# A change to a kernel

A Trainium2 kernel in Tile. Each change is traced through the code before it is run; then its result is given, and at the end why.

## The inputs

From the reference program:

~~~python
D_MODEL = 1024
BATCH = 1
SEQ = 512
DEPTH = 2
N_MIXERS = 2
RMS_EPS = 1e-6
GM_CHUNK = 128
GM_WIDTH = 2 * D_MODEL
GM_GROUPS = 8
GM_GROUP_DIM = GM_WIDTH // GM_GROUPS
RET_QK_DIM = 256
RET_HEADS = D_MODEL // RET_QK_DIM
RET_V_DIM = 2 * D_MODEL // RET_HEADS
RET_CHUNK = 128
ROPE_BASE = 10000.0
D_FF = 4 * D_MODEL
N_A = (DEPTH + 1) // 2
N_B = DEPTH // 2
kernel_name = "hybrid_gmlp_retention_trunk"
_drawn_inputs = setup_inputs
def setup_inputs(seed: int = 0) -> dict:
    key = jax.random.key(seed)
    ks = jax.random.split(key, 16)
    f32 = jnp.float32
    nrm = lambda k, shape, scale: jax.random.normal(k, shape, f32) * scale
    return {
        "x": nrm(ks[0], (BATCH, SEQ, D_MODEL), 1.0),
        "norm_mix_g": 1.0 + nrm(ks[1], (DEPTH, D_MODEL), 0.02),
        "norm_ffn_g": 1.0 + nrm(ks[2], (DEPTH, D_MODEL), 0.02),
        "a_w_in": nrm(ks[3], (N_A, D_MODEL, 2 * GM_WIDTH), D_MODEL ** -0.5),
        "a_b_in": nrm(ks[4], (N_A, 2 * GM_WIDTH), 0.02),
        "a_v_norm_g": 1.0 + nrm(ks[5], (N_A, GM_WIDTH), 0.02),
        "a_w_s": nrm(ks[6], (N_A, GM_GROUPS, GM_CHUNK, GM_CHUNK), GM_CHUNK ** -0.5),
        "a_b_s": 1.0 + nrm(ks[7], (N_A, GM_GROUPS, GM_CHUNK), 0.02),
        "a_w_out": nrm(ks[8], (N_A, GM_WIDTH, D_MODEL), GM_WIDTH ** -0.5),
        "b_w_in": nrm(ks[9], (N_B, D_MODEL, 2 * RET_HEADS * (RET_QK_DIM + RET_V_DIM)), D_MODEL ** -0.5),
        "b_head_norm_g": 1.0 + nrm(ks[10], (N_B, RET_HEADS * RET_V_DIM), 0.02),
        "b_w_out": nrm(ks[11], (N_B, RET_HEADS * RET_V_DIM, D_MODEL), (RET_HEADS * RET_V_DIM) ** -0.5),
        "mlp_w1": nrm(ks[12], (DEPTH, D_MODEL, D_FF), D_MODEL ** -0.5),
        "mlp_w2": nrm(ks[13], (DEPTH, D_FF, D_MODEL), D_FF ** -0.5),
        "final_norm_g": 1.0 + nrm(ks[14], (D_MODEL,), 0.02),
    }
def setup_inputs(seed=0):
    import zlib
    import numpy as np
    out = dict(_drawn_inputs(seed))
    spreads = {}
    factors = {'a_b_in': 2.947,
     'a_v_norm_g': 16.573,
     'a_b_s': 18.127,
     'b_head_norm_g': 147.601,
     'final_norm_g': 23.462,
     'norm_ffn_g': 4.578}
    for name, (base, spread) in spreads.items():
        noise = np.random.default_rng([zlib.crc32(name.encode()), seed]).standard_normal(out[name].shape)
        drawn = base * np.exp(spread * noise) if base else spread * noise
        out[name] = __import__('jax').numpy.asarray(drawn.astype(out[name].dtype))
    for name, factor in factors.items():
        out[name] = (out[name] * factor).astype(out[name].dtype)
    return out
~~~

## The kernel

This version passes the check below. Parts that the changes do not touch are left out, as marked.

~~~python
from contextlib import ExitStack
import numpy as np
import concourse.bass as bass
import concourse.tile as tile
from concourse import mybir
from concourse.masks import make_identity
from concourse._compat import with_exitstack
F32 = mybir.dt.float32
F32R = mybir.dt.float32r
I32 = mybir.dt.int32
AF = mybir.ActivationFunctionType
ALU = mybir.AluOpType
PSUM = bass.MemoryType.PSUM
P = 128
T = 512
D = 1024
KD = D // P
NT = T // P
FF = 4096
GW = 2048
H = 4
DK = 256
DV = 512
EPS = 1e-6
class Raw:
    def __init__(self, src, parts=1, adds=(), over=None):
        self.src, self.parts, self.tile, self.done = src, parts, None, 0
        self.adds, self.over, self.next, self.slot, self.split, self.uses = adds, over, None, None, 0, 0
        if over is not None:
            over.next = self
    def free(self):
        return self.split >= self.uses and (self.next is None or self.next.free())
class Piece:
    def __init__(self, raw, view, shape, raws=(), make=None, over=None):
        self.raws, self.view, self.shape = [raw, *raws], view, shape
        self.make, self.over = make, over
        self.src = self.hi = self.lo = None
def pieces_f(w, rows, cols):
    out = []
    for c in range(cols[0], cols[1], 256):
        raw = Raw(w[rows[0] : rows[1], c : c + 256].rearrange("(k p) n -> p k n", p=P))
        for i in range(2):
            out.append(Piece(raw, (slice(None), slice(None), slice(i * P, (i + 1) * P)), [P, 8, P]))
    return out
def pieces_t(w, rows, cols, parts=1):
    out = []
    for r in range(rows[0], rows[1], 512):
        raw = Raw(w[r : r + 512, cols[0] : cols[1]].rearrange("(k p) n -> p k n", p=P), parts)
        for i in range(2):
            out.append(Piece(raw, (slice(None), slice(2 * i, 2 * i + 2), slice(None)), [P, 2, 512]))
    return out
def pieces_o(w, rows, cols):
    out = []
    for c in range(cols[0], cols[1], 512):
        raw = Raw(w[rows[0] : rows[1], c : c + 512].rearrange("(k p) n -> p k n", p=P))
        for i in range(2):
            out.append(Piece(raw, (slice(None), slice(None), slice(i * 256, (i + 1) * 256)), [P, 4, 256]))
    return out
@with_exitstack
def trunk(ctx, tc, x, norm_mix_g, norm_ffn_g, a_w_in, a_b_in, a_v_norm_g, a_w_s, a_b_s, a_w_out,
# ... lines 61 to 63 left out
    keep = ctx.enter_context(tc.tile_pool(name="keep", bufs=1))
    wts = ctx.enter_context(tc.tile_pool(name="wts", bufs=3))
    bigp = ctx.enter_context(tc.tile_pool(name="bigp", bufs=17))
    work = ctx.enter_context(tc.tile_pool(name="work", bufs=2))
    psum = ctx.enter_context(tc.tile_pool(name="psum", bufs=6, space=PSUM))
    LOOK = 3
    extra = []
    def big(shape, dt, name):
        return bigp.tile(shape, dt, tag="big", name=name)
    def tmp(name, tag, bufs=2):
        return work.tile([P, T], F32, tag=tag, name=name, bufs=bufs)
    def zt(name):
        return tmp(name, "z", 4)
    def acc(name):
        return psum.tile([P, 512], F32, tag="acc", name=name, bufs=6)
    def mis(name):
        return psum.tile([P, 512], F32, tag="mis", name=name, bufs=2)
    def f32(ap):
        return ap.bitcast(F32)
    ident = keep.tile([P, P], F32, name="ident")
    onesr = keep.tile([P, P], F32R, name="onesr")
    rows = keep.tile([P, P], F32, name="rows")
    rows2 = keep.tile([16, P], F32, name="rows2")
    gT = keep.tile([P, 80], F32, name="gT")
    wide = keep.tile([P, D], F32, name="wide")
    rbc, r2bc = wide[:, 0:T], wide[:, T:D]
    r4 = keep.tile([P, NT], F32, name="r4")
    rh4 = keep.tile([P, NT], F32, name="rh4")
    ssqv = keep.tile([P, NT, 4], F32, name="ssqv")
    rs4 = keep.tile([P, NT], F32, name="rs4")
    ssf = keep.tile([P, NT, 2], F32, name="ssf")
    ms0 = keep.tile([P, NT], F32, name="ms0")
    mhalf = keep.tile([P, NT], F32, name="mhalf")
    keep.tile([P, 336], F32, name="fill")
# ... lines 98 to 112 left out
    nc.scalar.copy(out=onesr, in_=rows)
    MIX, FFN, VG, HG, BU = 0, 16, 32, 48, 64
    order, steps, raws, pending = [], [], [], []
    pos = {"raw": 0, "piece": 0, "low": 0, "done": 0}
    def load_part(r):
        s = r.src.shape[1] // r.parts
        i = r.done
        nc.sync.dma_start(out=r.tile[:, i * s : (i + 1) * s, :], in_=r.src[:, i * s : (i + 1) * s, :])
        r.done += 1
    def place(r):
# ... lines 123 to 126 left out
        if used.count("own") < 2:
            r.slot = "own"
            return wts.tile(shape, F32, tag="raw", name=name, bufs=2)
# ... lines 130 to 151 left out
    def prep_tiles(i):
        p = order[i]
        p.hi = wts.tile(p.shape, F32R, tag="wH", name=f"wH{i}", bufs=4)
        p.lo = wts.tile(p.shape, F32R, tag="wL", name=f"wL{i}", bufs=3)
    def prep(upto, low=None):
        low = upto if low is None else low
        while pos["piece"] < min(upto, len(order)):
            p = order[pos["piece"]]
            if p.over is not None:
                lower(order.index(p.over) + 1)
            while any(raws.index(r) >= pos["raw"] for r in p.raws):
                load_raws()
                if any(raws.index(r) >= pos["raw"] for r in p.raws):
                    lower(pos["low"] + 1)
            prep_tiles(pos["piece"])
            p.src = p.make() if p.make else p.raws[0].tile[p.view]
            nc.scalar.copy(out=p.hi, in_=p.src)
            pos["piece"] += 1
        lower(low)
    def lower(low):
        while pos["low"] < min(low, len(order)):
            p = order[pos["low"]]
            nc.vector.tensor_sub(out=p.lo, in0=p.src, in1=f32(p.hi))
            for r in p.raws:
                r.split += 1
            pos["low"] += 1
            load_raws()
    def launch(g):
        if next(g, "end") != "end":
            pending.append(g)
    def advance():
        for g in list(pending):
            if next(g, "end") == "end":
                pending.remove(g)
    def flush():
        while pending:
            advance()
    def refill():
        n = pos["done"]
        prep(n + (LOOK if n >= 4 else 1), n + (LOOK - 1 if n >= 4 else 1))
    def step(fn, *ps):
        for p in ps:
            order.append(p)
            raws.extend(r for r in p.raws if r not in raws)
            for r in p.raws:
                r.uses += 1
        steps.append((fn, ps))
    def do(fn):
        step(lambda: fn())
    def mm3(ps, ah, al, bh, bl, start, stop, resumed=False):
        for i, (a, b) in enumerate(((ah, bh), (ah, bl), (al, bh))):
            nc.tensor.matmul(ps, lhsT=a, rhs=b, start=start and i == 0, stop=stop and i == 2, skip_group_check=resumed)
    state = {}
    def norm_chunk(k, gcol):
        norm_split(k, gcol)
        squares(k, gcol)
    def fresh_h(k):
        if k % 4 == 0:
            for h, n in ((hH, "hH"), (hL, "hL")):
                t = big([P, 4, T], F32R, f"{n}{k}")
                h[k : k + 4] = [t[:, i, :] for i in range(4)]
    def norm_split(k, gcol):
        fresh_h(k)
        g = gT[:, gcol + k : gcol + k + 1]
        nc.vector.tensor_scalar_mul(hH[k], xT[k], g)
        nc.vector.scalar_tensor_tensor(out=hL[k], in0=xT[k], scalar=g, in1=f32(hH[k]), op0=ALU.mult, op1=ALU.subtract)
    def squares(k, gcol):
        if k == 0:
            state["ssq"] = tmp(f"ssq{gcol}", "ssq", 1)
            nc.scalar.activation(state["ssq"], xT[k], AF.Square)
        else:
            sq = tmp(f"sq{gcol}_{k}", "sq")
            nc.scalar.activation(sq, xT[k], AF.Square)
            nc.gpsimd.tensor_tensor(out=state["ssq"], in0=state["ssq"], in1=sq, op=ALU.add)
    def rsqrt(dst, a, n):
        nc.gpsimd.tensor_tensor(out=dst, in0=a, in1=mhalf[:, 0:n], op=ALU.pow)
    def over_tokens(v):
        return v.unsqueeze(2).broadcast_to([P, NT, P])
    def by_token(v):
        return v.rearrange("p (n j) -> p n j", j=P)
    diag_mask = ident.unsqueeze(1).broadcast_to([P, NT, P])
    def split(src, name, low=nc.vector):
        tag = "uz" if src.shape[1] == T else "small"
        hi, lo = [work.tile(list(src.shape), F32R, tag=tag, name=f"{name}_{i}", bufs=2) for i in range(2)]
        nc.scalar.copy(out=hi, in_=src)
        low.tensor_tensor(out=lo, in0=src, in1=f32(hi), op=ALU.subtract)
        return hi, lo
    def stats(ssq, dst, scale, name):
        hi, lo = split(ssq, f"st_{name}", nc.gpsimd)
        yield
        ps = mis(f"st_{name}")
        nc.tensor.matmul(ps, lhsT=onesr, rhs=hi, start=True, stop=False)
        nc.tensor.matmul(ps, lhsT=onesr, rhs=lo, start=False, stop=True)
        own = tmp(f"own_{name}", "uz")
        a = work.tile([P, NT], F32, tag="ms", name=f"ms_{name}", bufs=2)
        nc.vector.tensor_tensor(out=by_token(own), in0=by_token(ps), in1=diag_mask, op=ALU.mult)
        nc.vector.tensor_reduce(out=a, in_=by_token(own), op=ALU.add, axis=mybir.AxisListType.X)
        nc.vector.tensor_scalar(out=a, in0=a, scalar1=scale, scalar2=EPS, op0=ALU.mult, op1=ALU.add)
        rsqrt(dst, a, NT)
        yield
    def spread(src, dst, name):
        d = []
        for part in split(src, f"sp_{name}"):
            dg = work.tile([P, T], F32R, tag="uz", name=f"dg{len(d)}_{name}", bufs=2)
            nc.vector.tensor_tensor(out=by_token(dg), in0=diag_mask, in1=over_tokens(f32(part)), op=ALU.mult)
            d.append(dg)
        yield
        ps = mis(f"bc_{name}")
        nc.tensor.matmul(ps, lhsT=onesr, rhs=d[0], start=True, stop=False)
        nc.tensor.matmul(ps, lhsT=onesr, rhs=d[1], start=False, stop=True)
        nc.scalar.copy(out=dst, in_=ps)
    def norm(name, wide=True, square=False):
        yield from stats(state["ssq"], r4, 1.0 / D, name)
        if wide:
            yield from spread(r4, rbc, name)
            if square:
                nc.scalar.activation(r2bc, rbc, AF.Square)
    def mm_f(p, ps, bH, bL, ks, last):
        for k in ks:
            mm3(ps, p.hi[:, k, :], p.lo[:, k, :], bH[k], bL[k], k == 0, k == last)
    def mm_o(p, t, ps, bH, bL):
        ts = slice(t * P, (t + 1) * P)
        for k in range(4):
            mm3(ps, p.hi[:, k, ts], p.lo[:, k, ts], bH[:, k, :], bL[:, k, :], k == 0, k == 3)
    def feat(p, bufs, evac, name, behind=None, bank=acc):
        def run(p):
            ps = bank(name)
            mm_f(p, ps, *bufs(), range(8), 7)
            advance()
            refill()
            if behind:
                behind()
            launch(evac(ps))
        step(run, p)
    def feat_late(p, q, bufs, evacs, name, cut, behind=None):
        def run(p, q):
            pa, pb = acc(f"{name}a"), acc(f"{name}b")
            flush()
            for ks in (range(cut), range(cut, 8)):
                for r, ps in ((p, pa), (q, pb)):
                    mm_f(r, ps, *bufs(), ks, 7)
            advance()
            refill()
            if behind:
                behind()
            launch(evacs[0](pa))
            launch(evacs[1](pb))
        step(run, p, q)
    def tokens(plist, bufs, evac, name, behind=None, last=None, banks=(acc,) * 4):
        accs = {}
        behind = behind or {}
        def one(i):
            def run(p):
                if i == 0:
                    for n in range(NT):
                        accs[n] = banks[n](f"{name}_{n}")
                aH, aL = bufs()
                for n in range(NT):
                    s = slice(n * P, (n + 1) * P)
                    for k in range(2):
                        kk = 2 * i + k
                        mm3(accs[n], aH[kk][:, s], aL[kk][:, s], p.hi[:, k, :], p.lo[:, k, :], kk == 0, kk == 7)
                advance()
                refill()
                if i in behind:
                    behind[i]()
                if i == 3:
                    for n in range(NT):
                        launch(evac(n, accs[n]))
            return run
        for i, p in enumerate(plist[:2] if last else plist):
            step(one(i), p)
        if last:
            step(lambda *ps: last(bufs, accs, evac, *ps), *plist[2:])
    def hs():
        return hH, hL
    win = a_w_in[0]
# ... lines 329 to 331 left out
    def load_x(b, h=None):
        s = slice(0, 256) if h is None else slice(h * P, (h + 1) * P)
        nc.sync.dma_start(out=xr2[b // 2][:, b % 2, :, s], in_=xb[:, :, b * 256 + s.start : b * 256 + s.stop])
    def load_a():
        bx["v"] = big([P, GW], F32, "bvb")
        nc.sync.dma_start(out=bx["v"], in_=a_b_in[0, GW : 2 * GW].partition_broadcast(P))
        bx["ws"] = big([P, 2, 8, P], F32, "ws")
        nc.sync.dma_start(out=bx["ws"][:, 0], in_=a_w_s[0].rearrange("g t s -> t g s"))
    def columns(src, lo, hi):
        n = hi - lo
        ps = mis(f"g_t{lo}")
        nc.tensor.transpose(ps[:, 0:n], src[0:n, :], ident[0:n, 0:n])
        nc.vector.tensor_copy(gT[:, lo:hi], ps[:, 0:n])
    def x_chunk(k, first=None):
        ps = (mis, acc)[k // 2 % 2](f"xt{k}")
        for n in range(NT):
# ... lines 348 to 359 left out
    def ws_prep():
        w = bx["ws"]
        for i in range(2):
            ps = mis(f"wst{i}")
            for g in range(4):
                nc.tensor.transpose(ps[:, g * P : (g + 1) * P], w[:, 0, 4 * i + g, :], ident)
            nc.scalar.copy(out=w[:, 1, 4 * i : 4 * i + 4, :], in_=ps.rearrange("p (g t) -> p g t", t=P))
        nc.gpsimd.affine_select(out=w[:, 1], in_=w[:, 1], pattern=[[0, 8], [1, P]], compare_op=ALU.is_ge, fill=0.0, base=0, channel_multiplier=-1)
        bsh = bx["bs"] = w[:, 0]
        nc.sync.dma_start(out=bsh, in_=a_b_s[0].partition_broadcast(P))
    def evac_v(j):
        def ev(n, ps):
            if n == 0:
                v_raw[j] = big([P, NT, 512], F32, f"v{j}")
            z, v = zt(f"vz{j}_{n}"), v_raw[j][:, n, :]
            nc.vector.scalar_tensor_tensor(out=z, in0=ps, scalar=r4[:, n : n + 1], in1=bx["v"][:, j * 512 : (j + 1) * 512], op0=ALU.mult, op1=ALU.add)
            nc.scalar.activation(v, z, AF.Gelu_apprx_tanh)
            nc.scalar.activation(z, v, AF.Square, accum_out=ssqv[:, n, j : j + 1])
            return iter(())
        return ev
    def v_stats():
        s = work.tile([P, NT], F32, tag="ms", name="ssv", bufs=2)
        a = work.tile([P, NT], F32, tag="ms2", name="msv", bufs=1)
        nc.vector.tensor_reduce(out=s, in_=ssqv, op=ALU.add, axis=mybir.AxisListType.X)
        nc.vector.tensor_scalar(out=a, in0=s, scalar1=1.0 / GW, scalar2=EPS, op0=ALU.mult, op1=ALU.add)
        rsqrt(rs4, a, NT)
        v_scale(0)
    def v_scale(j):
        for n in range(NT):
            v = v_raw[j][:, n, :]
            nc.scalar.activation(v, v, AF.Copy, scale=rs4[:, n : n + 1])
    def evac_u(f):
        def ev(ps):
            j, c = f // 4, f % 4
            if c == 0:
                gu[j] = big([P, 4, T], F32, f"gu{j}")
            z = zt(f"uz{f}")
            nc.vector.tensor_mul(z, ps, rbc)
            nc.scalar.activation(gu[j][:, c, :], z, AF.Gelu_apprx_tanh, bias=gT[:, BU + f : BU + f + 1])
            return iter(())
        return ev
    def gate(f):
        j, c, g = f // 4, f % 4, f // 2
        ps = mis(f"sg{f}")
# ... lines 404 to 423 left out
        launch(gen())
    def evac_x(gcol=None, scaled=False):
        def ev(i, ps):
            if scaled:
                t = tmp(f"xs{i}", "uz")
                nc.vector.tensor_mul(t, ps, r2bc)
                nc.vector.tensor_add(xT[i], xT[i], t)
            else:
                nc.vector.tensor_add(xT[i], xT[i], ps)
            if gcol is not None:
                norm_chunk(i, gcol)
        return ev
    def out_piece(p, i, h, name, gcol=None, between=None, behind=None, act=None, bank=acc, scaled=False):
        ev = evac_x(gcol, scaled)
        hi, lo = act or (yH, yL)
        def run(p):
            for t in range(2):
                ps = bank(f"{name}{h}_{i}{t}")
                mm_o(p, t, ps, hi[h], lo[h])
                if t == 1:
                    advance()
                    refill()
                    if behind:
                        behind()
                elif between:
                    between()
                ev(2 * i + t, ps)
        step(run, p)
    def nxt(g, times=1):
        return lambda: [next(g, None) for _ in range(times)]
    nrm = norm("mix0")
    vl = [pieces_t(win, (0, D), (GW + 512 * j, GW + 512 * (j + 1)), parts=4 if j == 0 else 1) for j in range(4)]
    accs0 = {}
    def two_chunks(i):
        prep(i + 2)
        for k in (2 * i + 2, 2 * i + 3):
            x_chunk(k)
        for k in (2 * i, 2 * i + 1):
            squares(k, MIX)
    def first_chunk(k):
        p = order[0]
        x_chunk(k, [lambda: nc.scalar.copy(out=p.hi[:, k, :], in_=p.raws[0].tile[:, k, :]),
                    lambda: nc.vector.tensor_sub(out=p.lo[:, k, :], in0=p.raws[0].tile[:, k, :], in1=f32(p.hi[:, k, :]))])
    def v0(i):
        def run(p):
            if i == 0:
                for n in range(NT):
                    accs0[n] = acc(f"v0_{n}")
            if i in (1, 2):
                two_chunks(i)
            for k in range(2):
                kk = 2 * i + k
                if i == 0 and k == 1:
                    two_chunks(0)
                if i == 3:
                    prep(5 + k)
                    if k == 0:
                        squares(6, MIX)
                        squares(7, MIX)
                    else:
                        next(nrm)
                wh, wl = p.hi[:, k, :], p.lo[:, k, :]
                for j, (h, w) in enumerate(((hH, wh), (hH, wl), (hL, wh))):
                    if kk == 0 and j == 1:
                        first_chunk(1)
                    for n in range(NT):
                        nc.tensor.matmul(accs0[n], lhsT=h[kk][:, n * P : (n + 1) * P], rhs=w, start=kk == 0 and j == 0, stop=kk == 7 and j == 2)
                if i == 2 and k == 0:
                    columns(rows, 16, 80)
            if i == 3:
                next(nrm)
                for n in range(NT):
                    launch(evac_v(0)(n, accs0[n]))
                next(nrm)
        return run
    for i, p in enumerate(vl[0]):
        step(v0(i), p)
    tokens(vl[1], hs, evac_v(1), "v1", banks=(acc, acc, mis, mis))
    tokens(vl[2], hs, evac_v(2), "v2", {0: nxt(nrm), 1: ws_prep})
    tokens(vl[3], hs, evac_v(3), "v3")
    ul = [pieces_f(win, (0, D), (512 * j, 512 * (j + 1))) for j in range(4)]
    ol = [pieces_o(a_w_out[0], (512 * j, 512 * (j + 1)), (0, D)) for j in range(4)]
    def U(j, i, f=None):
        feat(ul[j][i], hs, evac_u(4 * j + i), f"u{j}_{i}", (lambda: gate(f)) if f is not None else None)
    def O(j, i, f=None):
        out_piece(ol[j][i], i, j, "o", FFN if j == 3 else None, behind=(lambda: gate(f)) if f is not None else None)
    do(advance)
    U(0, 0)
# ... lines 512 to 535 left out
    for i in range(4):
        O(2, i, 13 + i if i < 3 else None)
    do(flush)
    for i in range(4):
        O(3, i)
    aH, aL, aF, tok = {}, {}, {}, {}
    def evac_n(l, q, i):
        def ev(ps):
# ... lines 544 to 547 left out
            if ("rbc", l) in state:
                r = zt(f"r{i}")
                nc.vector.scalar_tensor_tensor(out=r, in0=ps, scalar=0.0, in1=rbc, op0=ALU.max, op1=ALU.mult)
                nc.scalar.activation(a, r, AF.Square)
                return
            nc.scalar.activation(a, ps, AF.Relu)
            while ("rbc", l) not in state:
                yield
            nc.vector.tensor_mul(a, a, rbc)
# ... lines 557 to 559 left out
    def split_a(l, i):
        b = 6 + i // 4
        if i % 4 == 0:
            aH[b] = big([P, 4, T], F32R, f"aH{l}_{i}")
            aL[b] = big([P, 4, T], F32R, f"aL{l}_{i}")
        h, lo, a = aH[b][:, i % 4, :], aL[b][:, i % 4, :], aF[b][:, i % 4, :]
        nc.scalar.copy(out=h, in_=a)
        nc.vector.tensor_sub(out=lo, in0=a, in1=f32(h))
    def last_acts():
        return tuple([d[j][:, c, :] for j in (6, 7) for c in range(4)] for d in (aH, aL))
    def seven(w, row, col, a, dst, name, plan=range(7), behind={}):
        def part(i, j):
            r, c = row + 512 * i, col + 512 * j
            return w[r : r + 512, c : c + 512].rearrange("(k p) n -> p k n", p=P)
        t1 = Raw(part(0, 0), adds=[part(0, 1)])
        t2 = Raw(part(1, 1), adds=[part(1, 1)], over=t1)
        t4 = Raw(part(1, 0), adds=[part(1, 0)], over=t2)
        wraws = [Raw(part(0, 0)), t1, Raw(part(1, 0)), t2, Raw(part(1, 1)), Raw(part(0, 1), adds=[part(1, 1)]), t4]
        pl = [[Piece(r, (slice(None), slice(2 * i, 2 * i + 2), slice(None)), [P, 2, 512]) for i in range(2)] for r in wraws]
        parts, banks = {}, {}
        BANK = "acbacaa"
        FIRST = (0, 1, 2)
        OUT = [((0, 0), ALU.add), ((1, 1), ALU.add), ((0, 0), ALU.add), ((0, 1), ALU.subtract), ((0, 1), ALU.add), ((1, 1), ALU.subtract), ((1, 0), ALU.add)]
        def one(s, i):
            then = dict(zip(plan, plan[1:])).get(s)
            def run(p):
                bk = BANK[s]
                if i == 0 and s in FIRST:
                    banks[bk] = [acc(f"sm{name}{bk}{t}") for t in range(2)]
                for t in range(2):
                    for k in range(2):
                        kk = 2 * i + k
                        mm3(banks[bk][t], *parts[s](kk, t), p.hi[:, k, :], p.lo[:, k, :], s in FIRST and kk == 0, kk == 3, True)
                advance()
                refill()
                if i == 0 and then is not None:
                    parts[then] = a(then)
                if (s, i) in behind:
                    behind[s, i]()
                if i == 1:
                    (m, n), op = OUT[s]
                    for t in range(2):
                        v = dst[n][:, 2 * m + t, :]
                        if (n, m) in fresh:
                            nc.scalar.activation(v, banks[bk][t], AF.Copy, scale=1.0 if op == ALU.add else -1.0)
                        else:
                            nc.vector.tensor_tensor(out=v, in0=v, in1=banks[bk][t], op=op)
                    fresh.discard((n, m))
            return run
        def begin():
            parts[plan[0]] = a(plan[0])
        return t1, begin, [lambda s=s: [step(one(s, i), pl[s][i]) for i in range(2)] for s in plan]
    lo_t, hi_t = slice(0, T // 2), slice(T // 2, T)
    def half(v):
        return v.rearrange("p (k t) -> p k t", t=T // 2)
    def side_split(sp):
        return lambda k, t: tuple(sp[:, j, k, t * P : (t + 1) * P] for j in range(2))
    def side_acts(b, name):
        sums = {}
        def block(h, ts, c):
            return aF[b + h][:, 2 * c : 2 * c + 2, ts]
        def src(s, c):
            if s in (0, 2, 6):
                return block(*((0, lo_t), None, (1, lo_t), None, None, None, (1, hi_t))[s], c)
            if s == 1:
                sums["s", c] = half(tmp(f"sa{name}{c}", "uz"))
                nc.vector.tensor_sub(out=sums["s", c], in0=block(0, hi_t, c), in1=block(1, hi_t, c))
            elif s == 3:
                nc.vector.tensor_sub(out=sums["s", c], in0=sums["s", c], in1=block(0, lo_t, c))
            elif s == 4:
                nc.vector.tensor_add(out=sums["s", c], in0=sums["s", c], in1=block(1, lo_t, c))
            else:
                sums["d", c] = half(tmp(f"sd{name}{c}", "sq"))
                nc.vector.tensor_sub(out=sums["d", c], in0=block(0, lo_t, c), in1=block(0, hi_t, c))
                return sums["d", c]
            return sums["s", c]
        def make(s):
            sp = big([P, 2, 4, T // 2], F32R, f"sp{name}{s}")
            for c in range(2):
                v = src(s, c)
                hi, lo = sp[:, 0, 2 * c : 2 * c + 2, :], sp[:, 1, 2 * c : 2 * c + 2, :]
                nc.scalar.copy(out=hi, in_=v)
                nc.vector.tensor_sub(out=lo, in0=v, in1=f32(hi))
            return side_split(sp)
        return make
    def side_h(gcol, name):
        sums = {}
        def g(k):
            return gT[:, gcol + k : gcol + k + 1]
        def scaled(c, k0, ts):
            t = half(sums["all"][:, 2 + c, :])
            for i in range(2):
                k = k0 + 2 * c + i
                nc.scalar.activation(t[:, i, :], xT[k][:, ts], AF.Copy, scale=g(k))
            return t
        def combine(out, c, k0, ts, t):
            for i in range(2):
                k = k0 + 2 * c + i
                nc.vector.scalar_tensor_tensor(out=out[:, i, :], in0=xT[k][:, ts], scalar=g(k), in1=t[:, i, :], op0=ALU.mult, op1=ALU.subtract)
        def make(s):
            if s in (0, 2, 6):
                k0, t0 = ((0, 0), None, (4, 0), None, None, None, (4, 2))[s]
                return lambda k, t: tuple(v[k0 + k][:, (t0 + t) * P : (t0 + t + 1) * P] for v in (hH, hL))
            sp = big([P, 2, 4, T // 2], F32R, f"sp{name}{s}")
            for c in range(2):
                hi, lo = sp[:, 0, 2 * c : 2 * c + 2, :], sp[:, 1, 2 * c : 2 * c + 2, :]
                if s == 1:
                    if c == 0:
                        sums["all"] = big([P, 4, T], F32, f"sa{name}")
                    v = half(sums["all"][:, c, :])
                    combine(v, c, 0, hi_t, scaled(c, 4, hi_t))
                elif s == 5:
                    v = scaled(c, 0, hi_t)
                    combine(v, c, 0, lo_t, v)
                else:
                    v = half(sums["all"][:, c, :])
                    combine(v, c, 0 if s == 3 else 4, lo_t, v)
                if s == 3:
                    nc.scalar.activation(hi, v, AF.Copy, scale=-1.0)
                    nc.vector.scalar_tensor_tensor(out=lo, in0=v, scalar=-1.0, in1=f32(hi), op0=ALU.mult, op1=ALU.subtract)
                else:
                    nc.scalar.copy(out=hi, in_=v)
                    nc.vector.tensor_sub(out=lo, in0=v, in1=f32(hi))
            return side_split(sp)
        return make
    fresh = set()
    def dense(l, hooks):
        pl = pieces_f(mlp_w1[l], (0, D), (0, 1024))
        do(lambda: extra.append(big([P, 2048], F32, f"more{l}")))
        feat_late(pl[0], pl[1], hs, (evac_n(l, 0, 0), evac_n(l, 0, 1)), f"up{l}0", 7)
        for i in range(2, 8):
            feat(pl[i], hs, evac_n(l, 0, i), f"up{l}0_{i}", hooks.get(i))
        for q in range(3):
            pl = pieces_f(mlp_w1[l], (0, D), (1024 * (q + 1), 1024 * (q + 2)))
            _, first, products = seven(mlp_w2[l], 1024 * q, 0, side_acts(2 * q, f"{l}{q}"), tok, f"{l}{q}", (0, 1, 2, 3, 5, 4, 6) if q == 2 else range(7))
            do(first)
            i = j = 0
            for what in "upupupupuupuupp" if q == 2 else "upupupupupupupu":
                if what == "p":
                    products[j]()
                    j += 1
                    if q == 2 and j == 7:
                        do(lambda: [split_a(l, i) for i in range(4, 8)])
                else:
                    feat(pl[i], hs, evac_n(l, q + 1, i), f"up{l}{q + 1}_{i}", bank=mis)
                    i += 1
                    if q == 2 and i == 8:
                        do(lambda: [split_a(l, i) for i in range(4)])
        do(lambda: extra.clear())
    def got_rbc(l, g):
        next(g, None)
        state["rbc", l] = True
    nrm_f0 = norm("ffn0")
    def tok0():
        for c in range(2):
            tok[c] = big([P, NT, 512], F32, f"ytok{c}")
        fresh.update((n, m) for n in range(2) for m in range(2))
    def down_last(gcol, ahead):
        pl = pieces_f(mlp_w2[0], (3072, 4096), (0, D))
        ev = evac_x(gcol)
        def back(i):
            ps = mis(f"yt{i}")
            for n in range(NT):
                nc.tensor.transpose(ps[:, n * P : (n + 1) * P], tok[i // 4][:, n, (i % 4) * P : (i % 4 + 1) * P], ident)
            nc.vector.tensor_add(xT[i], xT[i], ps)
        def evac(i):
            return lambda ps: (ev(i, ps), iter(()))[1]
        feat_late(pl[0], pl[1], last_acts, (evac(0), evac(1)), "dn0", 4, lambda: (back(0), back(1)))
        for i in range(2, 8):
            feat(pl[i], last_acts, evac(i), f"dn0_{i}", lambda i=i: back(i))
            if i in ahead:
                ahead[i]()
    do(tok0)
    dense(0, {2: nxt(nrm_f0), 3: nxt(nrm_f0), 4: nxt(nrm_f0), 5: lambda: got_rbc(0, nrm_f0)})
    do(flush)
    bw = b_w_in[0]
    QW, KW, VW, GWT = 0, H * DK, 2 * H * DK, 2 * H * DK + H * DV
    vF, hooks = {}, {}
    t1, begin_v, vprod = seven(bw, 0, VW, side_h(MIX + 8, "v"), vF, "v", (0, 1, 2, 3, 5, 4, 6), hooks)
    down_last(MIX + 8, {4: lambda: raws.append(t1)})
    nrm1 = norm("mix1")
    tab, qk, vv, pp, oo, gt = {}, {}, {}, {}, {}, {}
    POFF = [0, 512, 896, 1152]
    def load_b():
        tab["t"] = big([P, 4, T], F32, "tab")
        tab["raw"] = [zt(f"trg{i}") for i in range(2)]
        for i in range(2):
            nc.sync.dma_start(out=tab["raw"][i], in_=trig[:, i, :])
        load_decay(0)
    def load_decay(h):
        nc.sync.dma_start(out=tab["t"][:, 2:4, :], in_=decay[:, h : h + 2, :])
    def trig_scaled():
        for i in range(2):
            nc.vector.tensor_mul(tab["t"][:, i, :], tab["raw"][i], rbc)
    def split_v(h, ns):
        if 0 in ns:
            vv[h] = [big([P, NT, DV], F32R, f"vv{n}{h}") for n in "HL"]
        for n in ns:
            hi, lo, v = vv[h][0][:, n, :], vv[h][1][:, n, :], vF[h][:, n, :]
            nc.scalar.activation(hi, v, AF.Copy, scale=r4[:, n : n + 1])
            nc.vector.scalar_tensor_tensor(out=lo, in0=v, scalar=r4[:, n : n + 1], in1=f32(hi), op0=ALU.mult, op1=ALU.subtract)
    def rope(h, which, pa, pb):
        cos, sin = tab["t"][:, 0, :], tab["t"][:, 1, :]
        if which == 0:
            qk[h] = (big([P, 4, T], F32R, f"qkH{h}"), big([P, 4, T], F32R, f"qkL{h}"))
        while "tab" not in state:
            yield
        m = [zt(f"m{h}{which}{i}") for i in range(4)]
        nc.vector.tensor_mul(m[0], pa, cos)
        nc.vector.tensor_mul(m[3], pa, sin)
        nc.vector.tensor_mul(m[1], pb, sin)
        nc.vector.tensor_mul(m[2], pb, cos)
        nc.gpsimd.tensor_tensor(out=m[0], in0=m[0], in1=m[1], op=ALU.subtract)
        nc.gpsimd.tensor_tensor(out=m[2], in0=m[2], in1=m[3], op=ALU.add)
        yield
        for i, mm in ((0, m[0]), (1, m[2])):
            hi, lo = qk[h][0][:, 2 * which + i, :], qk[h][1][:, 2 * which + i, :]
            nc.scalar.copy(out=hi, in_=mm)
            nc.vector.tensor_sub(out=lo, in0=mm, in1=f32(hi))
    def qk_pieces(h, behind, banks=acc):
        out = []
        for which in range(2):
            c0 = (QW, KW)[which] + h * DK
            pl = pieces_f(bw, (0, D), (c0, c0 + DK))
            got = []
            def evac(ps, which=which, got=got):
                got.append(ps)
                return rope(h, which, *got) if len(got) == 2 else iter(())
            for i in range(2):
                n = 2 * which + i
                out.append(lambda p=pl[i], evac=evac, n=n, bank=(acc, banks)[which]: feat(p, hs, evac, f"qk{h}{n}", behind.get(n), bank))
        return out
    def qk_unit(h, behind={}):
        for p in qk_pieces(h, behind):
            p()
    def evac_vv(h):
        def ev(n, ps):
            if n == 0:
                vv[h] = (big([P, NT, DV], F32R, f"vvH{h}"), big([P, NT, DV], F32R, f"vvL{h}"))
            hi, lo = vv[h][0][:, n, :], vv[h][1][:, n, :]
            nc.scalar.activation(hi, ps, AF.Copy, scale=r4[:, n : n + 1])
            nc.vector.scalar_tensor_tensor(out=lo, in0=ps, scalar=r4[:, n : n + 1], in1=f32(hi), op0=ALU.mult, op1=ALU.subtract)
            return iter(())
        return ev
    def scores(h, j):
        if j == 0:
            pp[h] = (big([P, 1280], F32R, f"pH{h}"), big([P, 1280], F32R, f"pL{h}"))
        qh, ql = qk[h]
        n = T - j * P
        ps = mis(f"sc{h}{j}")
        js, iss = slice(j * P, (j + 1) * P), slice(j * P, T)
        for d in range(2):
            mm3(ps[:, :n], qh[:, 2 + d, js], ql[:, 2 + d, js], qh[:, d, iss], ql[:, d, iss], d == 0, d == 1)
        def gen():
            pm = tmp(f"pm{h}{j}", "sq")
            hi, lo = pp[h][0][:, POFF[j] : POFF[j] + n], pp[h][1][:, POFF[j] : POFF[j] + n]
            nc.vector.tensor_mul(pm[:, :n], ps[:, :n], tab["t"][:, 2 + h % 2, :n])
            nc.scalar.copy(out=hi, in_=pm[:, :n])
            yield
            nc.vector.tensor_sub(out=lo, in0=pm[:, :n], in1=f32(hi))
        launch(gen())
    def av(h, c):
        if c == 0:
            oo[h] = gt[h] if h < 3 else big([P, 4, T], F32, f"o{h}")
        vhi, vlo = vv[h]
        ph, pl = pp[h]
        ps = mis(f"av{h}{c}")
        cs = slice(c * P, (c + 1) * P)
        for j in range(NT):
            s = slice(POFF[j], POFF[j] + T - j * P)
            mm3(ps[:, j * P :], vhi[:, j, cs], vlo[:, j, cs], ph[:, s], pl[:, s], j == 0, j == NT - 1)
        def gen():
            o = oo[h][:, c, :]
            if c == 0:
                state["ssqh"] = tmp(f"ssqh{h}", "ssq", 1)
                nc.scalar.activation(state["ssqh"], ps, AF.Square)
            else:
                sq = tmp(f"sqh{h}{c}", "sq")
                nc.scalar.activation(sq, ps, AF.Square)
                nc.gpsimd.tensor_tensor(out=state["ssqh"], in0=state["ssqh"], in1=sq, op=ALU.add)
            gain = gT[:, HG + 4 * h + c : HG + 4 * h + c + 1]
            if h < 3:
                nc.vector.scalar_tensor_tensor(out=o, in0=ps, scalar=gain, in1=o, op0=ALU.mult, op1=ALU.mult)
                return
            nc.scalar.activation(o, ps, AF.Copy, scale=gain)
            yield
            yield
            nc.vector.tensor_mul(o, o, gt[h][:, c, :])
        launch(gen())
    def head_norm(h):
        yield from stats(state["ssqh"], rh4, 1.0 / DV, f"h{h}")
        yield from spread(rh4, r2bc, f"h{h}")
    def make_y(h, cs):
        if 0 in cs:
            yH[h] = big([P, 4, T], F32R, f"ryH{h}")
            yL[h] = big([P, 4, T], F32R, f"ryL{h}")
        def gen():
            for c in cs:
                nc.vector.tensor_mul(oo[h][:, c, :], oo[h][:, c, :], r2bc)
                nc.scalar.copy(out=yH[h][:, c, :], in_=oo[h][:, c, :])
            for c in cs:
                nc.vector.tensor_sub(out=yL[h][:, c, :], in0=oo[h][:, c, :], in1=f32(yH[h][:, c, :]))
            return
            yield
        launch(gen())
    def evac_g(h, c):
        def ev(ps):
            if c == 0:
                gt[h] = big([P, 4, T], F32, f"gt{h}")
            z = zt(f"gz{h}{c}")
            nc.vector.tensor_mul(z, ps, rbc)
            nc.scalar.activation(gt[h][:, c, :], z, AF.Silu)
            return iter(())
        return ev
    def v_unit(h, behind=None):
        tokens(pieces_t(bw, (0, D), (VW + h * DV, VW + (h + 1) * DV)), hs, evac_vv(h), f"vv{h}", behind)
    def g_unit(h, behind):
        pl = pieces_f(bw, (0, D), (GWT + h * DV, GWT + (h + 1) * DV))
        for i in range(4):
            feat(pl[i], hs, evac_g(h, i), f"g{h}_{i}", behind.get(i))
    def o_unit(h, gcol=None, behind=None):
        behind = behind or {}
        pl = pieces_o(b_w_out[0], (h * DV, (h + 1) * DV), (0, D))
        for i in range(4):
            out_piece(pl[i], i, h, "ro", gcol, between=behind.get((i, 0)), behind=behind.get(i))
    def each(fn, h):
        return {i: (lambda i=i: fn(h, i)) for i in range(4)}
    def finish_head(h):
        g = head_norm(h)
        return {0: nxt(g, 3), (2, 0): nxt(g), 2: lambda: make_y(h, (0, 1)), 3: lambda: make_y(h, (2, 3))}
    def both(*fns):
        return lambda: [f() for f in fns]
    def with_scores(h, of):
        hn, sc = head_norm(of), each(scores, h)
        fin = {0: nxt(hn), 1: nxt(hn, 2), 2: both(nxt(hn), lambda: make_y(of, (0, 1))), 3: lambda: make_y(of, (2, 3))}
        return {i: both(sc[i], fin[i]) for i in range(4)}
    def begin_values():
        extra.append(big([P, 2048], F32, "morev"))
        fresh.update((n, m) for n in range(2) for m in range(2))
        for n in range(2):
            vF[n] = big([P, NT, DV], F32, f"vF{n}")
        load_b()
        begin_v()
    def norm_ready():
        next(nrm1, None)
        trig_scaled()
        state["tab"] = True
    hooks.update({(0, 0): nxt(nrm1), (1, 0): norm_ready})
    do(begin_values)
    turns = qk_pieces(0, {0: nxt(nrm1, 2)}, mis) + qk_pieces(1, {}, mis)
    vprod[0]()
    turns[0]()
    for p, t in zip(vprod[1:], turns[1:]):
        t()
        p()
    turns[7]()
    do(lambda: extra.clear())
    sc = each(scores, 0)
    g_unit(0, {0: sc[0], 1: both(sc[1], lambda: split_v(0, (0, 1))), 2: both(sc[2], lambda: split_v(0, (2, 3))), 3: sc[3]})
    g_unit(1, each(av, 0))
    vs = with_scores(1, 0)
    v_unit(2, {0: vs[0], 1: both(vs[1], lambda: split_v(1, (0, 1))), 2: both(lambda: split_v(1, (2, 3)), vs[2]), 3: vs[3]})
    do(lambda: load_decay(2))
    g_unit(2, each(av, 1))
    o_unit(0, behind=finish_head(1))
    qk_unit(2)
    o_unit(1, behind=each(scores, 2))
    qk_unit(3, each(av, 2))
    v_unit(3, with_scores(3, 2))
    g_unit(3, each(av, 3))
    o_unit(2, behind=finish_head(3))
    o_unit(H - 1, gcol=FFN + 8)
    def to_tokens(c, n):
        if n == 0:
            tok[c] = big([P, NT, 512], F32, f"xtok{c}")
        ps = mis(f"tt{c}{n}")
        for k in range(4):
            nc.tensor.transpose(ps[:, k * P : (k + 1) * P], xT[4 * c + k][:, n * P : (n + 1) * P], ident)
        nc.scalar.copy(out=tok[c][:, n, :], in_=ps)
    nrm_f1 = norm("ffn1")
    def evac_last(c):
        def ev(n, ps):
            xv = tok[c][:, n, :]
            nc.vector.tensor_add(xv, xv, ps)
            nc.scalar.activation(tmp(f"fsq{c}{n}", "sq"), xv, AF.Square, accum_out=ssf[:, n, c : c + 1])
            if c == 0:
                nc.vector.tensor_scalar(out=ms0[:, n : n + 1], in0=ssf[:, n, 0:1], scalar1=1.0 / D, scalar2=EPS, op0=ALU.mult, op1=ALU.add)
                nc.gpsimd.tensor_tensor(out=xv, in0=xv, in1=wide[:, 0:512], op=ALU.mult)
            return iter(())
        return ev
    def finish(n):
        a, y = [work.tile([P, 1], F32, tag=f"f{i}", name=f"f{i}_{n}", bufs=2) for i in "ay"]
        nc.vector.scalar_tensor_tensor(out=a, in0=ssf[:, n, 1:2], scalar=1.0 / D, in1=ms0[:, n : n + 1], op0=ALU.mult, op1=ALU.add)
        rsqrt(y, a, 1)
        o = [zt(f"out{i}{n}") for i in range(2)]
        nc.vector.scalar_tensor_tensor(out=o[1], in0=tok[1][:, n, :], scalar=y, in1=wide[:, 512:D], op0=ALU.mult, op1=ALU.mult)
        nc.sync.dma_start(out=out[0, n * P : (n + 1) * P, 512:1024], in_=o[1])
        nc.scalar.activation(o[0], tok[0][:, n, :], AF.Copy, scale=y)
        nc.scalar.dma_start(out=out[0, n * P : (n + 1) * P, 0:512], in_=o[0])
    def ends(bufs, accs, evac, *ps):
        aH, aL = bufs()
        for n in range(NT):
            s = slice(n * P, (n + 1) * P)
            for i, p in enumerate(ps):
                for k in range(2):
                    kk = 4 + 2 * i + k
                    mm3(accs[n], aH[kk][:, s], aL[kk][:, s], p.hi[:, k, :], p.lo[:, k, :], False, kk == 7)
            launch(evac(n, accs[n]))
            finish(n)
    tt = {2: [(0, 0), (0, 1)], 3: [(0, 2)], 4: [(0, 3)], 5: [(1, 0)], 6: [(1, 1)], 7: [(1, 2), (1, 3)]}
    norms = {2: nxt(nrm_f1), 3: nxt(nrm_f1), 4: nxt(nrm_f1), 5: lambda: got_rbc(1, nrm_f1)}
    def behind_up0(i):
        for a in tt[i]:
            to_tokens(*a)
        if i in norms:
            norms[i]()
    def load_gain():
        nc.sync.dma_start(out=wide, in_=final_norm_g.partition_broadcast(P))
# ... lines 978 to 995 left out
    def warm_up(n):
        warm = mis("warm")
        for _ in range(n):
            nc.tensor.matmul(warm[:, 0:P], lhsT=ident, rhs=ident, start=True, stop=True)
# ... lines 1000 to 1005 left out
    for fn, ps in steps:
# ... lines 1007 to 1010 left out
_INS = ["x", "norm_mix_g", "norm_ffn_g", "a_w_in", "a_b_in", "a_v_norm_g", "a_w_s", "a_b_s", "a_w_out",
        "b_w_in", "b_head_norm_g", "b_w_out", "mlp_w1", "mlp_w2", "final_norm_g"]
_OUTS = [((1, T, D), "float32")]
def _tables():
    f = np.float32
    lin = np.arange(DK // 2, dtype=f) * f(1.0 / (DK // 2 - 1))
    lin[-1] = 1.0
    inv = f(1.0) / np.power(10000.0, lin.astype(np.float64)).astype(f)
    ang = (np.arange(T, dtype=f)[:, None] * inv[None, :]).astype(np.float64)
    trig = np.stack([np.cos(ang).T, np.sin(ang).T], axis=1).astype(f)
    lg = np.log((f(1.0) - f(2.0) ** (f(-5.0) - np.arange(H, dtype=f))).astype(f)).astype(np.float64)
    diff = np.arange(T)[None, :] - np.arange(P)[:, None]
    dec = np.where(diff[None] >= 0, np.exp(lg[:, None, None] * np.maximum(diff, 0)[None]), 0.0)
    dec = (dec * DK**-0.5).astype(f).transpose(1, 0, 2)
    return np.ascontiguousarray(trig), np.ascontiguousarray(dec)
def kernel(**inputs):
# ... lines 1027 to 1033 left out
    for name, a in given:
        a = np.ascontiguousarray(a)
        arrays[f"in_{name}_dram"] = a
        args.append(nc.dram_tensor(f"in_{name}_dram", a.shape, mybir.dt.from_np(a.dtype), kind="ExternalInput").ap())
    for i, (shape, dtype) in enumerate(_OUTS):
        dt = mybir.dt.from_np(np.dtype(dtype))
        args.append(nc.dram_tensor(f"out_{i}_dram", shape, dt, kind="ExternalOutput").ap())
# ... lines 1041 to 1046 left out
~~~

## The check

Each version is built for the chip and then run in the instruction-level simulator with its race detector on. The run must end, and the outputs must be finite and agree with the reference within bounds. A version can fail by a data race, a semaphore race, a deadlock, NaN or inf, wrong values, a read of memory that it has not written, or a refusal by the build. The simulator fills memory that was never written with NaN and refuses most reads of bytes that still belong to an earlier tile. Tile gives a tile its slot at its first write; tiles of one tag take their slots in the order in which the code first writes them, while other ready work may be reordered; a deadlock over slots is found when the kernel is built. The race detector takes semaphore waits and drains, with what follows from them, as order. Queue order serves between TensorE's matmuls and transposes, except in the row-tile case below; on another engine it does not order a compute instruction's write after an earlier compute instruction's read, whatever the distance. It also counts as data races, when nothing orders them, two engines on one PSUM bank and 32-partition quadrant, reads included; two matmuls from different row tiles of one tiling mode into one bank and quadrant; and two Pool instructions in which different Q7 cores both read or both write the same 16 partitions, the cores being counted from each operand's start partition. A wait on an engine's compute instruction covers its earlier compute instructions. Most reads of SBUF or PSUM bytes last written under another tensor's name are refused, padding included.

## Change 1, to the kernel above

~~~diff
--- before.py
+++ after.py
@@ -273,15 +273,18 @@
         ts = slice(t * P, (t + 1) * P)
         for k in range(4):
             mm3(ps, p.hi[:, k, ts], p.lo[:, k, ts], bH[:, k, :], bL[:, k, :], k == 0, k == 3)
-    def feat(p, bufs, evac, name, behind=None, bank=acc):
+    def feat(p, bufs, evac, name, behind=None, bank=acc, first=False):
         def run(p):
             ps = bank(name)
             mm_f(p, ps, *bufs(), range(8), 7)
             advance()
             refill()
+            if first:
+                launch(evac(ps))
             if behind:
                 behind()
-            launch(evac(ps))
+            if not first:
+                launch(evac(ps))
         step(run, p)
     def feat_late(p, q, bufs, evacs, name, cut, behind=None):
         def run(p, q):
@@ -492,6 +495,7 @@
                     columns(rows, 16, 80)
             if i == 3:
                 next(nrm)
+                prep(7)
                 for n in range(NT):
                     launch(evac_v(0)(n, accs0[n]))
                 next(nrm)
@@ -635,11 +639,13 @@
             return sums["s", c]
         def make(s):
             sp = big([P, 2, 4, T // 2], F32R, f"sp{name}{s}")
+            vs = []
             for c in range(2):
-                v = src(s, c)
-                hi, lo = sp[:, 0, 2 * c : 2 * c + 2, :], sp[:, 1, 2 * c : 2 * c + 2, :]
-                nc.scalar.copy(out=hi, in_=v)
-                nc.vector.tensor_sub(out=lo, in0=v, in1=f32(hi))
+                vs.append(src(s, c))
+                nc.scalar.copy(out=sp[:, 0, 2 * c : 2 * c + 2, :], in_=vs[c])
+            for c in range(2):
+                hi, lo = (sp[:, j, 2 * c : 2 * c + 2, :] for j in range(2))
+                nc.vector.tensor_sub(out=lo, in0=vs[c], in1=f32(hi))
             return side_split(sp)
         return make
     def side_h(gcol, name):
@@ -661,25 +667,29 @@
                 k0, t0 = ((0, 0), None, (4, 0), None, None, None, (4, 2))[s]
                 return lambda k, t: tuple(v[k0 + k][:, (t0 + t) * P : (t0 + t + 1) * P] for v in (hH, hL))
             sp = big([P, 2, 4, T // 2], F32R, f"sp{name}{s}")
+            if s == 1:
+                sums["all"] = big([P, 4, T], F32, f"sa{name}")
+            vs = []
             for c in range(2):
-                hi, lo = sp[:, 0, 2 * c : 2 * c + 2, :], sp[:, 1, 2 * c : 2 * c + 2, :]
-                if s == 1:
-                    if c == 0:
-                        sums["all"] = big([P, 4, T], F32, f"sa{name}")
-                    v = half(sums["all"][:, c, :])
-                    combine(v, c, 0, hi_t, scaled(c, 4, hi_t))
-                elif s == 5:
-                    v = scaled(c, 0, hi_t)
+                if s in (1, 5):
+                    t = scaled(c, *((4, hi_t) if s == 1 else (0, hi_t)))
+                if s == 5:
+                    v = t
                     combine(v, c, 0, lo_t, v)
                 else:
                     v = half(sums["all"][:, c, :])
-                    combine(v, c, 0 if s == 3 else 4, lo_t, v)
+                    if s == 1:
+                        combine(v, c, 0, hi_t, t)
+                    else:
+                        combine(v, c, 0 if s == 3 else 4, lo_t, v)
+                nc.scalar.activation(sp[:, 0, 2 * c : 2 * c + 2, :], v, AF.Copy, scale=-1.0 if s == 3 else 1.0)
+                vs.append(v)
+            for c in range(2):
+                hi, lo = (sp[:, j, 2 * c : 2 * c + 2, :] for j in range(2))
                 if s == 3:
-                    nc.scalar.activation(hi, v, AF.Copy, scale=-1.0)
-                    nc.vector.scalar_tensor_tensor(out=lo, in0=v, scalar=-1.0, in1=f32(hi), op0=ALU.mult, op1=ALU.subtract)
+                    nc.vector.scalar_tensor_tensor(out=lo, in0=vs[c], scalar=-1.0, in1=f32(hi), op0=ALU.mult, op1=ALU.subtract)
                 else:
-                    nc.scalar.copy(out=hi, in_=v)
-                    nc.vector.tensor_sub(out=lo, in0=v, in1=f32(hi))
+                    nc.vector.tensor_sub(out=lo, in0=vs[c], in1=f32(hi))
             return side_split(sp)
         return make
     fresh = set()
@@ -735,7 +745,7 @@
     bw = b_w_in[0]
     QW, KW, VW, GWT = 0, H * DK, 2 * H * DK, 2 * H * DK + H * DV
     vF, hooks = {}, {}
-    t1, begin_v, vprod = seven(bw, 0, VW, side_h(MIX + 8, "v"), vF, "v", (0, 1, 2, 3, 5, 4, 6), hooks)
+    t1, begin_v, vprod = seven(bw, 0, VW, side_h(MIX + 8, "v"), vF, "v", range(7), hooks)
     down_last(MIX + 8, {4: lambda: raws.append(t1)})
     nrm1 = norm("mix1")
     tab, qk, vv, pp, oo, gt = {}, {}, {}, {}, {}, {}
@@ -772,6 +782,8 @@
         nc.gpsimd.tensor_tensor(out=m[0], in0=m[0], in1=m[1], op=ALU.subtract)
         nc.gpsimd.tensor_tensor(out=m[2], in0=m[2], in1=m[3], op=ALU.add)
         yield
+        if h == 0:
+            yield
         for i, mm in ((0, m[0]), (1, m[2])):
             hi, lo = qk[h][0][:, 2 * which + i, :], qk[h][1][:, 2 * which + i, :]
             nc.scalar.copy(out=hi, in_=mm)
@@ -787,7 +799,7 @@
                 return rope(h, which, *got) if len(got) == 2 else iter(())
             for i in range(2):
                 n = 2 * which + i
-                out.append(lambda p=pl[i], evac=evac, n=n, bank=(acc, banks)[which]: feat(p, hs, evac, f"qk{h}{n}", behind.get(n), bank))
+                out.append(lambda p=pl[i], evac=evac, n=n, bank=(acc, banks)[which]: feat(p, hs, evac, f"qk{h}{n}", behind.get(n), bank, h > 0))
         return out
     def qk_unit(h, behind={}):
         for p in qk_pieces(h, behind):
@@ -873,10 +885,12 @@
         return ev
     def v_unit(h, behind=None):
         tokens(pieces_t(bw, (0, D), (VW + h * DV, VW + (h + 1) * DV)), hs, evac_vv(h), f"vv{h}", behind)
+    def g_pieces(h, behind={}, banks=(acc,) * 4):
+        pl = pieces_f(bw, (0, D), (GWT + h * DV, GWT + (h + 1) * DV))
+        return [lambda i=i: feat(pl[i], hs, evac_g(h, i), f"g{h}_{i}", behind.get(i), banks[i]) for i in range(4)]
     def g_unit(h, behind):
-        pl = pieces_f(bw, (0, D), (GWT + h * DV, GWT + (h + 1) * DV))
-        for i in range(4):
-            feat(pl[i], hs, evac_g(h, i), f"g{h}_{i}", behind.get(i))
+        for p in g_pieces(h, behind):
+            p()
     def o_unit(h, gcol=None, behind=None):
         behind = behind or {}
         pl = pieces_o(b_w_out[0], (h * DV, (h + 1) * DV), (0, D))
@@ -894,7 +908,7 @@
         fin = {0: nxt(hn), 1: nxt(hn, 2), 2: both(nxt(hn), lambda: make_y(of, (0, 1))), 3: lambda: make_y(of, (2, 3))}
         return {i: both(sc[i], fin[i]) for i in range(4)}
     def begin_values():
-        extra.append(big([P, 2048], F32, "morev"))
+        extra.extend(big([P, 2048], F32, f"morev{i}") for i in range(2))
         fresh.update((n, m) for n in range(2) for m in range(2))
         for n in range(2):
             vF[n] = big([P, NT, DV], F32, f"vF{n}")
@@ -906,7 +920,7 @@
         state["tab"] = True
     hooks.update({(0, 0): nxt(nrm1), (1, 0): norm_ready})
     do(begin_values)
-    turns = qk_pieces(0, {0: nxt(nrm1, 2)}, mis) + qk_pieces(1, {}, mis)
+    turns = qk_pieces(0, {0: nxt(nrm1, 2)}, mis) + g_pieces(0, banks=(acc, mis) * 2)
     vprod[0]()
     turns[0]()
     for p, t in zip(vprod[1:], turns[1:]):
@@ -915,7 +929,7 @@
     turns[7]()
     do(lambda: extra.clear())
     sc = each(scores, 0)
-    g_unit(0, {0: sc[0], 1: both(sc[1], lambda: split_v(0, (0, 1))), 2: both(sc[2], lambda: split_v(0, (2, 3))), 3: sc[3]})
+    qk_unit(1, {0: both(sc[0], lambda: split_v(0, range(4))), 1: sc[1], 2: sc[2], 3: sc[3]})
     g_unit(1, each(av, 0))
     vs = with_scores(1, 0)
     v_unit(2, {0: vs[0], 1: both(vs[1], lambda: split_v(1, (0, 1))), 2: both(lambda: split_v(1, (2, 3)), vs[2]), 3: vs[3]})
~~~

### Trace

1. Hunks in order.
 - `feat` gains `first`, which moves `launch(evac(ps))` ahead of `behind()`.
 - `v0`, i == 3: `prep(7)` before the v evacuations (tags raw, wH, wL).
 - `side_acts.make`: both high copies first, then both low subtractions (sp, uz, sq).
 - `side_h.make`: the same reordering, with high parts made by `activation(Copy, scale=±1)`.
 - The "v" plan changes from (0,1,2,3,5,4,6) to `range(7)`.
 - `rope`: one more yield when h == 0.
 - `qk_pieces`: `first` is `h > 0`.
 - `g_pieces` is new, with selectable banks.
 - `begin_values`: two `morev` tiles in tag big instead of one.
 - `turns`: the second four become g0 instead of qk1, on banks acc, mis, acc, mis; `qk_unit(1, ...)` moves after the products.

2. `prep(7)`: does it exhaust wH (4), wL (3) or raw? At i == 3 the loop has called `prep(5)` and `prep(6)`, so pieces 0 to 5 are split. Piece 6 belongs to the second raw of `vl[1]`, which can take the slot of the raw of pieces 2 and 3, both lowered. Its low part takes the wL slot of piece 3, whose last matmul was emitted just above. Its high part takes that of piece 2. None of these waits on `evac_v`. The next `refill` finds the piece already prepared, since `pos["piece"]` has advanced. Closed.

3. `side_acts.make`: does a held tile overrun a tag? For s == 1 two "uz" tiles are written, c = 0 and 1, with bufs 2. For s == 5 two "sq" tiles are written, bufs 2, and the subtractions read both; no third tile is written between. For s == 3 and 4, `sums["s", c]` is updated per c, and `vs[c]` keeps its own tile. Each low half reads the high half written in the first loop. Closed.

4. `side_h.make`, s == 1: `scaled(c, 4, hi_t)` writes row 2+c of `sums["all"]`, and `combine` writes row c. Rows for c = 0 and 1 are disjoint, so delaying the low parts loses nothing. s == 5: v is row 2+c, likewise distinct. s == 3: high = -v, low = -v - high, as before. `scale=1.0` gives the value of a copy. The shapes are [P,2,256] on both sides. The first writes are still `all`, then `sp`.

5. The plan `range(7)`: does any product depend on 5 before 4? BANK = "acbacaa": s4 accumulates on c after s1, s5 on a after s3, s6 on a after s5. The relative order on bank a is still 0,3,5,6, and on c 1,4. Output (0,1): s3 is first, with scale -1, then s4 adds. (1,1): s1 first, s5 subtracts. (1,0): s6 only. In `side_h`, make(4) needs rows 0 and 1 after make(3); make(5) touches only rows 2 and 3. Raw t4 follows t2, whose pieces are consumed in s3. Values agree.

6. The extra yield in `rope(0, ...)`: are z tiles (bufs 4) reused too soon, or scores read early? rope(0,0) is launched in turns[1]; "tab" is set in the behind of s1 i0. The muls come at the advance of s1 i1, the extra yield is spent in turns[2], and the copies come at s2 i0. rope(0,1) starts in turns[3], so its four z tiles follow those copies. Its muls are there, the extra yield is at s3 i0 and the copies at s3 i1. gz00 is first written in turns[4]. The first `scores(0, 0)` is later still. Closed.

7. PSUM banks. The acc order is a, a, qk00, qk01, c, c, b, b, g0_0, g0_2, with 6 slots. The b pair waits on the qk00 and qk01 banks, whose muls are emitted at s1 i1, before s2. g0_0 (turns[4]) takes a slot from b, read out at s2 i1; the a pair lives to s6, the c pair to s4. mis: qk02 and qk03 are released by rope(0,1)'s muls in turns[3]; g0_1 and g0_3 are each read by the gz mul in their own step. No bank is held across a later need for it.

8. `g_pieces(0)` inputs: `evac_g` reads `rbc`, written by the last stage of `nrm1` in `norm_ready` (s1 i0), before turns[4]. `hH`/`hL` still hold the mix1 split. `gt[0]` is allocated at c == 0. `banks=(acc, mis) * 2` has four entries, and the positional arguments of `feat` line up, `h > 0` landing in `first`.

9. Slots of tag big (17), the riskiest place. Whether xT takes two of them stands in left-out lines; the other SBUF pools leave little room elsewhere, so two are assumed. During the products, leaving out any raw that the left-out lines of `place` put there: xT 2, h 4, vF 2, morev 2, tab 1, qk0 2, sa 1, two sp, gt0 1 make 17. Before: one morev instead of two, no gt0, and two qk1 tiles that were first written only when sa and one sp were done, so fewer than 17. So by this count the peak grows, to all 17 slots.

10. After `extra.clear()`, raws in the morev tiles may still be unsplit. qk1_0: xT 2, h 4, vF 2, tab 1, qk0 2, gt0 1 and morev 2 are 14; pH0, vvH0 and vvL0 make 17. Then vF0 is released, and pL0 (written at the next advance) brings it back to 17. qkH1 may wait. Is that a cycle? The morev tiles are released when their raws' pieces are split, which needs wL slots freed by the matmuls of qk1 pieces; those need acc banks only, and four for qk1 plus two for g1 fit six. qk0 is released by the matmuls of `scores(0, 3)`, which need mis banks emptied into pH0. The release of qk0 does not need qkH1. A wait, not a cycle.

11. Order for `qk_unit(1)`: `split_v(0, range(4))` runs after all seven products, so vF0 is complete, and r4 still holds mix1. av(0,0) runs in g1_0 after its `advance()`, which emits the last pL0 part and the rope(1,1) copies. scores(1,0) in `v_unit(2)` finds qk1 ready. vF1 survives to `split_v(1, ...)`.

12. `first` for h = 2, 3: in `qk_unit(3, each(av, 2))` the rope muls precede av. They use z and acc; av uses mis, ssq and sq. Nothing shared.

13. `place` and `load_raws` are partly left out, so how a second entry of `extra` is used cannot be seen. The printed use is a list with append and clear, and each entry is [P,2048] F32, the size of a raw. No verdict rests on it.

14. Weighing: every dependence moved is still written before it is read, in the same tile name, and engine-to-engine order comes from Tile. The riskiest access is the use of big slots with two `morev` tiles beside `gt[0]`, likely closed by the count in step 9 and by the independent release in step 10. A slot deadlock in the unseen placement is the residual risk. The forecast is that the version passes.

Verdict before the run: it passes the check (chance of passing: 85 in 100).

### Result

The version passed the check. It also gave the right result on a Trainium2 chip.

## Why change 1 passed

A near version deadlocked:

~~~text
DeadlockException: Deadlock detected!
Tile raw81_5176 (needed by I-5177, InstDMACopy from kernel.py::120) is waiting for a slot of tag 'raw' of pool 'wts' (bufs=2); all of that tag's slots are held by raw77_4898, raw79_5046.
Tile pL0_5129 (needed by I-5171, InstTensorTensor from kernel.py::831) is waiting for a slot of tag 'big' of pool 'bigp' (bufs=17); all of that tag's slots are held by gt0_4878, hH0_4215, hH4_4347, hL0_4216, hL4_4348, morev0_4481, morev1_4482, pH0_5128, qkH0_4625, qkL0_4626, tab_4485, vF0_4483, vF1_4484, vvH0_5140, vvL0_5141, xT0_86, xT1_87.
If the tiles on a line above must be live at the same time, raise bufs= for their tag or give some of them another tag.
[cut]
~~~

From that version to this one:

~~~diff
--- before.py
+++ after.py
@@ -930,5 +930,5 @@
     do(lambda: extra.clear())
     sc = each(scores, 0)
-    qk_unit(1, {0: both(sc[0], lambda: split_v(0, (0, 1))), 1: both(sc[1], lambda: split_v(0, (2, 3))), 2: sc[2], 3: sc[3]})
+    qk_unit(1, {0: both(sc[0], lambda: split_v(0, range(4))), 1: sc[1], 2: sc[2], 3: sc[3]})
     g_unit(1, each(av, 0))
     vs = with_scores(1, 0)
~~~

The tightest place is tag `big` (17 slots) at the second piece of `qk_unit(1, ...)`. After the first piece, 17 tiles hold slots: two xT, four h, two vF, two morev, tab, two qk0, gt0, pH0, vvH0 and vvL0. The next `advance()` emits the first write of `pL0`, so a slot must come free. The nearest release is vF0, whose only remaining readers are in `split_v(0, ...)`.

Here `both(sc[0], lambda: split_v(0, range(4)))` writes all those readers behind the first piece, ahead of the write of `pL0`. vF0 can finish and give `pL0` its slot.

The near version read rows 2 and 3 of vF0 in the second piece's `behind()`, which runs after `advance()`. Its message names `pL0` waiting and lists exactly those 17 holders, vF0 among them. The write of `pL0` thus stood ahead of the reads that would free a slot; both sides use the Vector engine, so the later subtractions likely queued behind it. The raw81 wait is likely a consequence, since the splits that free raw77 and raw79 run on the same engine.

The rule comes from the code and the message: where both run on one engine that issues in the order written, the last readers of a tile must be written before the first write that needs its slot.

The trace in hindsight. The forecast was right, and step 10 decided it: 14 tiles plus pH0, vvH0 and vvL0 make 17, and "Then vF0 is released, and pL0 (written at the next advance) brings it back to 17". The message lists the same 17. Step 14 credits the count in step 9 and the independent release in step 10 more than this order.

One detail of step 10 is false: "mis banks emptied into pH0". `nc.vector.tensor_mul(pm[:, :n], ps[:, :n], ...)` empties the bank into `pm`, tag sq; pH0 is copied from that.

Step 9 assumed two xT slots because lines were left out; xT0 and xT1 in the message confirm them. Step 13's doubt about the unseen `place` and `load_raws` is settled for the build by the pass.

To carry over. When a change fills a tag to its last slot, list the holders at the next first write and check that the last readers of one of them do not wait behind that write; where they run on its engine in the order written, they must be written earlier, not in a hook that runs after `advance()`.
